# A change to a kernel

A Trainium2 kernel in raw Bass. Each change is traced through the code before it is run; then its result is given, and at the end why.

## The inputs

From the reference program:

~~~python
D_MODEL = 2048
BATCH = 1
SEQ = 256
DEPTH = 2
GRID_W = 64
CTX_LEN = 256
EPS = 1e-6
HEAD_DIM = 128
A_WIDTH = D_MODEL // 2
A_CH = 128
A_GROUPS = A_WIDTH // A_CH
CHUNK = 128
B_HEADS = (D_MODEL // 2) // HEAD_DIM
B_KV_HEADS = max(1, B_HEADS // 4)
B_GROUP = B_HEADS // B_KV_HEADS
B_Q_W = B_HEADS * HEAD_DIM
B_KV_W = B_KV_HEADS * HEAD_DIM
Q_BLOCK = 128
ROPE_THETA = 10000.0
AXIS_DIM = HEAD_DIM // 2
AB_SPLITS = (A_WIDTH, 2 * A_WIDTH, 3 * A_WIDTH, 3 * A_WIDTH + B_Q_W,
             3 * A_WIDTH + B_Q_W + B_KV_W, 3 * A_WIDTH + B_Q_W + 2 * B_KV_W)
AB_IN_W = 3 * A_WIDTH + 2 * B_Q_W + 2 * B_KV_W
AB_OUT_W = A_WIDTH + B_Q_W
DN_K_HEADS = D_MODEL // HEAD_DIM
DN_V_HEADS = 2 * DN_K_HEADS
DN_K_W = DN_K_HEADS * HEAD_DIM
DN_V_W = DN_V_HEADS * HEAD_DIM
DN_QKV_W = 2 * DN_K_W + DN_V_W
DN_IN_W = DN_QKV_W + DN_V_W + 4 * DN_V_HEADS
DN_CHUNK = 64
CONV_K = 5
kernel_name = 'hybrid_prefix_gmlp_gqa_gdn'
F32 = jnp.float32
_drawn_inputs = setup_inputs
def setup_inputs(seed: int = 0) -> dict:
    key = jax.random.key(seed)
    ks = jax.random.split(key, 20)
    n_even = (DEPTH + 1) // 2
    n_odd = DEPTH // 2
    def nrm(k, shape, scale):
        return jax.random.normal(k, shape, F32) * scale
    dt = jnp.exp(jax.random.uniform(ks[16], (n_odd, 2, DN_V_HEADS), F32,
                                    math.log(1e-3), math.log(1e-1)))
    return {
        'x': nrm(ks[0], (BATCH, SEQ, D_MODEL), 1.0),
        'c': nrm(ks[1], (BATCH, D_MODEL), 1.0),
        'ctx': nrm(ks[2], (BATCH, CTX_LEN, D_MODEL), 1.0),
        'c_ctx': nrm(ks[3], (D_MODEL,), 1.0),
        'norm_w': 1.0 + nrm(ks[4], (DEPTH, D_MODEL), 0.02),
        'ada_w': nrm(ks[5], (DEPTH, D_MODEL, 3 * D_MODEL), 0.5 * D_MODEL ** -0.5),
        'ada_b': nrm(ks[6], (DEPTH, 3 * D_MODEL), 0.02),
        'ab_w_in': nrm(ks[7], (n_even, D_MODEL, AB_IN_W), D_MODEL ** -0.5),
        'ab_w_out': nrm(ks[8], (n_even, AB_OUT_W, D_MODEL), AB_OUT_W ** -0.5),
        'sgu_w': nrm(ks[9], (n_even, A_GROUPS, CHUNK, CHUNK), CHUNK ** -0.5),
        'sgu_b': nrm(ks[10], (n_even, A_GROUPS, CHUNK), 0.02),
        'q_norm_w': 1.0 + nrm(ks[11], (n_even, HEAD_DIM), 0.02),
        'k_norm_w': 1.0 + nrm(ks[12], (n_even, HEAD_DIM), 0.02),
        'dn_w_in': nrm(ks[13], (n_odd, D_MODEL, DN_IN_W), D_MODEL ** -0.5),
        'dn_conv_w': nrm(ks[14], (n_odd, CONV_K, DN_QKV_W), CONV_K ** -0.5),
        'dn_a_log': jnp.log(jax.random.uniform(ks[15], (n_odd, 2, DN_V_HEADS), F32, 1.0, 16.0)),
        'dn_dt_bias': dt + jnp.log(-jnp.expm1(-dt)),
        'dn_norm_w': 1.0 + nrm(ks[17], (n_odd, HEAD_DIM), 0.02),
        'dn_w_out': nrm(ks[18], (n_odd, DN_V_W, D_MODEL), DN_V_W ** -0.5),
        'final_norm_w': 1.0 + nrm(ks[19], (D_MODEL,), 0.02),
    }
def setup_inputs(seed=0):
    import zlib
    import numpy as np
    out = dict(_drawn_inputs(seed))
    spreads = {}
    factors = {'norm_w': 7.126,
     'ada_b': 2.78,
     'sgu_b': 8.0,
     'q_norm_w': 8.0,
     'k_norm_w': 8.0,
     'dn_norm_w': 8.0,
     'final_norm_w': 2.912}
    for name, (base, spread) in spreads.items():
        noise = np.random.default_rng([zlib.crc32(name.encode()), seed]).standard_normal(out[name].shape)
        drawn = base * np.exp(spread * noise) if base else spread * noise
        out[name] = jnp.asarray(drawn.astype(out[name].dtype))
    for name, factor in factors.items():
        out[name] = (out[name] * factor).astype(out[name].dtype)
    return out
~~~

## The kernel

This version passes the check below. Parts that the changes do not touch are left out, as marked.

~~~python
from contextlib import ExitStack
import numpy as np
import concourse.bass as bass
from concourse import mybir
F32 = mybir.dt.float32
F32R = mybir.dt.float32r
U8 = mybir.dt.uint8
ALU = mybir.AluOpType
ACT = mybir.ActivationFunctionType
AX = mybir.AxisListType.X
P = 128
D = 2048
KT = D // P
SEG = 256
T = 2 * SEG
NT = T // P
# ... lines 17 to 22 left out
KH = D // HD
VH = 2 * KH
LEVELS = 7
B = 32
# ... lines 27 to 39 left out
def front_places():
    place, n = {}, 0
    def half(h):
# ... lines 43 to 74 left out
    for name, width in table:
# ... lines 76 to 80 left out
class Chain:
    def __init__(self, eng, sem):
        self.eng, self.sem, self.n = eng, sem, 0
    def link(self, ins):
        ins.then_inc(self.sem, 1)
        self.n += 1
        self.eng.wait_ge(self.sem, self.n)
def build(nc, xT, w_ada, w_in0, w_out0, w_in1, w_out1, small, mixc, sgu_b, masks, out, keep_x1, keep_g, keep_y):
    ctx = ExitStack()
    with ctx:
        def sb(name, shape, dt=F32):
            return ctx.enter_context(nc.sbuf_tensor(name, shape, dt))
        used = {}
        def sem(name):
            if name not in used:
                used[name] = ctx.enter_context(nc.semaphore(name))
            return used[name]
# ... lines 98 to 110 left out
        scope = ExitStack()
        count = [0]
        def cut(width, dt=F32):
            count[0] += 1
            return scope.enter_context(nc.sbuf_tensor(f"scratch{count[0]}", [P, width], dt))[:, :]
        ident = smc("ident")
# ... lines 117 to 159 left out
        scope.close()
# ... lines 161 to 168 left out
        so = cut(NT)
        rin = cut(NT)
# ... lines 171 to 196 stand in the diff
        qT = [cut(SEG), cut(SEG)]
        ktok = [cut(T), cut(T)]
# ... lines 199 to 206 left out
        b_fm, b_t, gts = vtok[0], [SR[n // 2][:, (n % 2) * SEG:(n % 2 + 1) * SEG] for n in range(6)], vtok[1][:, 0:SEG]
# ... lines 208 to 223 left out
        def CT(h, t):
            return CTb[h % 2][:, t * T:(t + 1) * T]
        def u4(ap):
            return ap.rearrange("p (u n) -> p u n", n=P)
        def q4(ap):
            return ap.rearrange("p (d v n) -> p d v n", v=2, n=P)
        def over4(ap):
            return ap.rearrange("p (o n) -> p o n", o=1).to_broadcast([P, 4, P])
        def each_v(ap):
# ... lines 233 to 238 stand in the diff
        PA, PB = pb[0], pb[1]
        base_bank = [pb[2 + g][:, :].rearrange("p (m s n) -> p m s n", s=2, n=B) for g in range(2)]
        block = ctx.enter_context(nc.Block())
# ... lines 242 to 255 left out
        def front_split_hi(eng, h):
            ring_wait(eng, "half", h)
            if h >= SPLIT:
                eng.wait_ge(sem("front_done"), h - SPLIT + 1)
            eng.activation(fh[h % SPLIT], ring[ring_slot("half", h)], ACT.Copy).then_inc(sem("front_hi"), 1)
        def front_split_lo(eng, h):
            eng.wait_ge(sem("front_hi"), h + 1)
            eng.tensor_tensor(fl[h % SPLIT], ring[ring_slot("half", h)], fh[h % SPLIT].bitcast(F32), ALU.subtract)\
# ... lines 264 to 291 left out
        def rear_split_hi(eng, s):
            eng.wait_ge(sem(f"rear_in{s % RAW}"), (s // RAW + 1) * 16)
            o = s - NDELTA
            if o >= 4:
                eng.wait_ge(sem("rear_done"), s - 3)
            elif o >= 2:
                eng.wait_ge(sem("ylo_ready"), KH)
            elif s >= 2:
                eng.wait_ge(sem("rear_done"), s - 1)
            eng.activation(buffers(s)[0], raw[:, s % RAW, :], ACT.Copy).then_inc(sem("rear_hi"), 1)
# ... lines 302 to 306 left out
        def _(sp):
# ... lines 308 to 345 left out
            sp.dma_start(keep_x1, xv[:, :, SEG:T]).then_inc(sem("x1_kept"), 16)
            for s in range(2, 10):
# ... lines 348 to 354 stand in the diff
                sp.dma_start(keep_y[0, h, :, :], yh.bitcast(F32)).then_inc(sem("y_kept"), 16)
                sp.dma_start(keep_y[1, h, :, :], yl.bitcast(F32)).then_inc(sem("y_kept"), 16)
            sp.wait_ge(sem("gt_copied"), 1)
            for t in range(NT):
                for dr in range(2):
                    p0 = (t % 2) * 2 * VH + dr * VH
                    dst = keep_g.rearrange("i (t d v n) -> i t d v n", t=NT, d=2, v=2)[:, t, dr, :, :]
# ... lines 362 to 364 left out
            for i in range(KH):
                base = 10 + 12 * i
# ... lines 367 to 405 left out
        def _(pe):
# ... lines 407 to 588 left out
            def v_quarter(h, v, q, bank):
                quarter(kqv_at(h) + 4 + 2 * v, q, bank[:, :], 0, T)
            def v_eighth(h, v, e, bank):
                s = kqv_at(h) + 4 + 2 * v + e // 4
                if e % 4 == 0:
                    wait_lo(pe, s)
                products(s, 2 * (e % 4), 2 * (e % 4) + 2, bank[:, :], 0, T, e == 0, e == 7)
            def z_eighth(h, q, bank):
                s = z_at(h) + q // 2
                if q % 2 == 0:
                    wait_lo(pe, s)
                w, r = buffers(s)
                for kk in range(2 * (q % 2), 2 * (q % 2) + 2):
                    k = (q // 2) * 4 + kk
                    wk, rk = w[:, kk * SEG:(kk + 1) * SEG], r[:, kk * SEG:(kk + 1) * SEG]
                    for tt in range(2):
                        ps = bank[:, tt * SEG:(tt + 1) * SEG]
                        t0 = SEG + tt * P
                        pe.matmul(ps, hhv[:, k, t0:t0 + P], wk, start=(k == 0 and tt == 0), stop=False)
                        pe.matmul(ps, hhv[:, k, t0:t0 + P], rk, start=False, stop=False)
                        done = pe.matmul(ps, hlv[:, k, t0:t0 + P], wk, start=False, stop=(k == KT - 1 and tt == 1))
                if q % 2:
                    done.then_inc(sem("rear_done"), 1)
# ... lines 612 to 653 left out
            def base(i, l):
                for g in range(2):
# ... lines 656 to 661 left out
                    for m in range(8):
                        k = 8 * g + m
                        for b in range(4):
                            bs = slice(b * B, (b + 1) * B)
# ... lines 666 to 736 stand in the diff
                    c = chunk(t, dr)
                    done = pe.matmul(pb[2][:, dr * SEG:(dr + 1) * SEG], kT[i % 2][:, c * P:(c + 1) * P],
                                     SR[t - 1][:, dr * SEG:(dr + 1) * SEG], start=True, stop=True)
                done.then_inc(sem("ks_made"), 1)
            def scan_vn(i, t):
                if t:
                    pe.wait_ge(sem("rr_ready"), 3 * i + t)
# ... lines 744 to 750 stand in the diff
                    rhs = RB[:, u * P:(u + 1) * P] if t else vtok[u % 2][:, c * P:(c + 1) * P]
                    done = pe.matmul(pb[3][:, u * P:(u + 1) * P], PF[t][:, u * P:(u + 1) * P], rhs,
                                     start=True, stop=True)
                done.then_inc(sem("vn_made"), 1)
            def scan_su(i, t):
                pe.wait_ge(sem("vk_ready"), 3 * i + t + 1)
                for dr in range(2):
                    c = chunk(t, dr)
                    done = pe.matmul(pb[4][:, dr * SEG:(dr + 1) * SEG], ktok[i % 2][:, c * P:(c + 1) * P],
                                     VK[:, dr * SEG:(dr + 1) * SEG], start=True, stop=True)
# ... lines 761 to 813 left out
            for j in range(2):
                done = pe.transpose(PA[:, j * P:(j + 1) * P], gcf[:, j * P:(j + 1) * P], ident)
# ... lines 816 to 819 left out
            v_quarter(0, 0, 0, pb[6])
            turn_k(0)
            v_quarter(0, 0, 1, pb[6])
            make_kk(0)
            v_quarter(0, 0, 2, pb[6])
            make_kq(0)
# ... lines 826 to 832 stand in the diff
                base(i, 0)
                if more:
# ... lines 835 to 859 left out
                if more:
                    k_quarter(n, 2, PA)
                else:
                    z_eighth(i, 3, PA)
                base(i, 4)
                if more:
                    k_quarter(n, 3, PA)
                    if i:
# ... lines 868 to 905 stand in the diff
                scan_vn(i, 0)
                if more:
                    v_quarter(n, 1, 1, PA)
                scan_su(i, 0)
                if more:
                    v_quarter(n, 1, 2, PA)
                scan_ks(i, 1)
                if more:
                    v_quarter(n, 1, 3, PA)
# ... lines 915 to 972 left out
        def _(act):
# ... lines 974 to 984 left out
            def norm_affine(layer, k):
# ... lines 986 to 995 left out
                act.activation(hhv[:, k, :], full, ACT.Copy).then_inc(sem("h_hi"), 1)
            def ada_rows(a, bank):
# ... lines 998 to 1000 left out
                act.activation(mrow[a % 2], bank[:, :], ACT.Copy).then_inc(sem("rows_ready"), 1)
# ... lines 1002 to 1030 left out
            def kv_copy(n):
                act.wait_ge(sem("front_done"), n + 3 if n < 2 else 2 * n + 2)
                dst = [kTa[:, 0:T], kTa[:, T:2 * T], a_vT, a_vn][n]
                act.activation(dst, pb[[0, 1, 6, 7][n]][:, :], ACT.Copy).then_inc(sem("kv_copied"), 1)
# ... lines 1035 to 1059 left out
            def pt_copy(n):
                for s, bank in enumerate((6, 3, 4)):
# ... lines 1062 to 1064 left out
                    act.activation(a_pt[:, s * T:(s + 1) * T], pb[bank][:, :], ACT.Copy).then_inc(sem("pt_copied"), 1)
# ... lines 1066 to 1070 left out
            for n in range(GROUPS):
# ... lines 1072 to 1088 left out
                act.activation(a_q, pb[0][:, :], ACT.Copy).then_inc(sem("q_copied"), 1)
# ... lines 1090 to 1095 left out
                act.activation(a_vT, pb[1][:, :], ACT.Copy).then_inc(sem("v_copied"), 1)
# ... lines 1097 to 1127 left out
            for k in range(KT):
                if k >= GROUPS:
                    act.wait_ge(sem("b_merged"), k - GROUPS + 1)
                act.activation(hhv[:, k, :], xv[:, k, :], ACT.Copy).then_inc(sem("merged_hi"), 1)
# ... lines 1132 to 1141 left out
            rear_split_hi(act, 0)
            rear_split_hi(act, 1)
# ... lines 1144 to 1147 left out
            act.wait_ge(sem("rear_done"), 2)
            act.activation(b_fm, PA[:, :], ACT.Copy).then_inc(sem("ba_copied"), 1)
# ... lines 1150 to 1156 stand in the diff
            act.activation(colv[:, BETA * 8:BETA * 8 + 8, :], b_t[4].rearrange("p (r h) -> p r h", h=VH),
                           ACT.Sigmoid).then_inc(sem("beta_ready"), 1)
            rear_split_hi(act, 4)
            act.wait_ge(sem("gt_made"), 1)
            act.activation(gts, PA[:, 0:SEG], ACT.Copy).then_inc(sem("gt_copied"), 1)
# ... lines 1162 to 1168 left out
            def decay_distance(h, t):
                act.wait_ge(sem(f"grow_in{h % 2}"), 16 * (h // 2 + 1))
                act.wait_ge(sem("cols_ready"), h + 1)
                for u in range(4):
                    us = slice(u * P, (u + 1) * P)
                    last = act.activation(CT(h, t)[:, us], CT(h, t)[:, us], ACT.Relu, scale=-1.0, bias=col(GC, h, t, u))
                last.then_inc(sem("e_min"), 1)
            def decay(h, t0=0, t1=NT):
                for t in range(t0, t1):
                    act.wait_ge(sem("e_min"), 4 * h + t + 1)
                    act.activation(CT(h, t), CT(h, t), ACT.Exp, scale=-1.0).then_inc(sem("e_exp"), 1)
# ... lines 1180 to 1189 left out
            def silu_z(h, bank):
# ... lines 1191 to 1193 left out
                act.activation(zs, bank[:, :], ACT.Silu).then_inc(sem("z_silu"), 1)
# ... lines 1195 to 1201 left out
            def inverse_root(h):
                act.wait_ge(sem("cf_ready"), h + 1)
                ch.link(act.activation(lnt[:, NT:2 * NT], den[h % 2], ACT.Ln))
                act.activation(invp, lnt[:, NT:2 * NT], ACT.Exp, scale=0.5).then_inc(sem("inv_ready"), 1)
            def output_root(h):
                act.wait_ge(sem("rin_ready"), h + 1)
                ch.link(act.activation(lnt[:, 0:NT], rin, ACT.Ln))
                act.activation(o_rstd, lnt[:, 0:NT], ACT.Exp, scale=-0.5).then_inc(sem("rstd_ready"), 1)
            def o_copy(h):
                act.wait_ge(sem("o_made"), h + 1)
                act.activation(ob, pb[7][:, :], ACT.Copy).then_inc(sem("o_copied"), 1)
# ... lines 1213 to 1217 left out
            def y_high(h, dst):
# ... lines 1219 to 1221 left out
                act.activation(dst, PB[:, :], ACT.Copy, scale=smc("o_w")).then_inc(sem("yhi_ready"), 1)
            def base_copy(i, l):
                for g in range(2):
                    act.wait_ge(sem("base_made"), 10 * i + 2 * l + g + 1)
                    act.wait_ge(sem("ut_made"), 12 * i + 2 * (l + 1) + g + 1)
                    s0 = 1 if l == 0 else 0
# ... lines 1228 to 1252 stand in the diff
            silu_q(0)
            keys(0)
            rear_split_hi(act, 8)
            inverse_root(0)
            for t in range(NT):
                decay_distance(0, t)
                decay(0, t, t + 1)
                if t == 0:
                    rear_split_hi(act, 9)
            rear_split_hi(act, 10)
# ... lines 1263 to 1265 left out
            for i in range(KH):
                n = i + 1
                more = n < KH
                base = 10 + 12 * i
# ... lines 1270 to 1289 left out
                if more:
                    rear_split_hi(act, base + 4)
                if not more:
                    rear_split_hi(act, base + 3)
                if i:
                    y_high(i - 1, yh)
                spread(i)
# ... lines 1297 to 1311 stand in the diff
                    rear_split_hi(act, base + 10)
                    rear_split_hi(act, base + 11)
                    rear_split_hi(act, base + 12)
                    silu_v(n, 1)
                    rear_split_hi(act, base + 13)
                    silu_z(i, PB)
                else:
                    silu_z(i, PA)
            rear_split_hi(act, NDELTA)
            rear_split_hi(act, NDELTA + 1)
# ... lines 1322 to 1339 left out
        def _(dve):
# ... lines 1341 to 1353 left out
            def affine(layer, k0, k1, added):
# ... lines 1355 to 1357 left out
                dve.scalar_tensor_tensor(out=affa[:, k0:k1, :], in0=mod[:, m + k0:m + k1, :], scalar=1.0,
                                         in1=nw.rearrange("p (k o) -> p k o", o=1).to_broadcast([P, k1 - k0, 2]),
                                         op0=ALU.add, op1=ALU.mult).then_inc(sem("aff_ready"), 1)
# ... lines 1361 to 1363 left out
            def norm_scale(layer, k):
# ... lines 1365 to 1367 left out
                ins = dve.tensor_tensor(norm_t(layer, k), xv[:, k, :], n_rinv, ALU.mult)
# ... lines 1369 to 1397 left out
            def rope(dst, turned, value, done):
                dve.wait_ge(sem(turned), value)
                ch.link(dve.tensor_tensor(a_rot, pb[4][:, 0:SEG], mc[:, MO["sin"][0]:MO["sin"][1]], ALU.mult))
                ch.link(dve.tensor_tensor(dst, dst, mc[:, MO["cos"][0]:MO["cos"][1]], ALU.mult))
                dve.tensor_tensor(dst, dst, a_rot, ALU.add).then_inc(sem(done), 1)
# ... lines 1403 to 1468 left out
            for t in range(KT):
                dve.wait_ge(sem("front_done"), HOUT + 2 * t + 2)
                for s in range(2):
                    sl = slice(s * SEG, (s + 1) * SEG)
                    dve.scalar_tensor_tensor(out=xv[:, t, sl], in0=pb[OBANK[t % 4]][:, sl],
                                             scalar=mod[:, 2 * KT + t, s:s + 1], in1=xres[:, t, sl],
                                             op0=ALU.mult, op1=ALU.add).then_inc(sem("x1_ready"), 1)
# ... lines 1476 to 1503 left out
            def conv_tap(dst, src, h, n, width, j):
# ... lines 1505 to 1514 left out
                ins = dve.scalar_tensor_tensor(out=o3[:, :, a:b], in0=i3[:, :, a + d:b + d], scalar=tap,
# ... lines 1516 to 1563 left out
            def level_mask(l):
                return LEVEL[:, l - 5, :, :].rearrange("p d (o n) -> p d o n", o=1).to_broadcast([P, 2, 2, P])
# ... lines 1566 to 1585 left out
            def tokens_v(h, v):
# ... lines 1587 to 1589 left out
                dve.tensor_tensor(u4(vtok[v]), u4(PB[:, :]), by, ALU.mult).then_inc(sem("vt_ready"), 1)
# ... lines 1591 to 1606 left out
            def root_argument(h):
                dve.wait_ge(sem("so_ready"), h + 1)
                dve.scalar_tensor_tensor(out=rin, in0=so, scalar=1.0 / HD, in1=epsq[h % 2], op0=ALU.mult,
                                         op1=ALU.add).then_inc(sem("rin_ready"), 1)
# ... lines 1611 to 1619 left out
            def y_low(h, dst, high):
                dve.wait_ge(sem("yhi_ready"), h + 1)
                dve.scalar_tensor_tensor(out=dst, in0=PB[:, :], scalar=smc("o_w"), in1=high.bitcast(F32),
                                         op0=ALU.mult, op1=ALU.subtract).then_inc(sem("ylo_ready"), 1)
            def turned(g):
                return UT[:, 2 * g * P:2 * (g + 1) * P].rearrange("p (m n) -> p m n", n=B)
            def masked(h, l, g):
                dve.wait_ge(sem("ut_made"), 12 * h + 2 * l + g + 1)
                dve.tensor_tensor(ZC[:, 8 * g:8 * g + 8, :].rearrange("p (t u) n -> p t u n", u=4),
                                  turned(g).rearrange("p (t u) n -> p t u n", u=4),
                                  SMALL[:, l, :, :, :].to_broadcast([P, 2, 4, B]), ALU.mult)\
                   .then_inc(sem("zc_ready"), 1)
# ... lines 1632 to 1637 stand in the diff
                for g in range(2):
                    dve.wait_ge(sem("base_made"), 10 * i + 2 * (l - 1) + g + 1)
                    dve.transpose(turned(g), base_bank[g][:, :, 1, :]).then_inc(sem("ut_made"), 1)
                for g in range(2):
                    masked(i, l, g)
            def turn_inverse(i):
# ... lines 1644 to 1668 stand in the diff
                    c = chunk(t, u // 2)
                    last = dve.scalar_tensor_tensor(
                        out=RB[:, u * P:(u + 1) * P], in0=pb[2][:, u * P:(u + 1) * P], scalar=col(NEGC, i, t, u),
                        in1=vtok[u % 2][:, c * P:(c + 1) * P], op0=ALU.mult, op1=ALU.add)
                last.then_inc(sem("rr_ready"), 1)
            def scan_vk(i, t):
                dve.wait_ge(sem("vn_made"), 4 * i + t + 1)
                dve.tensor_tensor(u4(VK), u4(pb[3][:, :]), coef(1, i, t), ALU.mult).then_inc(sem("vk_ready"), 1)
            def scan_vo(i, t):
                dve.wait_ge(sem("vn_made"), 4 * i + t + 1)
                dve.tensor_tensor(u4(VO[t]), u4(pb[3][:, :]), coef(0, i, t), ALU.mult).then_inc(sem("vo_ready"), 1)
            def scan_s(i, t):
                dve.wait_ge(sem("su_made"), 3 * i + t + 1)
                if t == 0:
                    dve.tensor_copy(SR[0], pb[4][:, :]).then_inc(sem("s_ready"), 1)
                    return
                dve.wait_ge(sem("s_ready"), 3 * i + t)
                for u in range(4):
                    us = slice(u * P, (u + 1) * P)
# ... lines 1688 to 1692 left out
            dve.tensor_tensor(b_t[3], pb[3][:, 0:SEG], flat(GC), ALU.subtract).then_inc(sem("gc_ready"), 1)
# ... lines 1694 to 1707 left out
            for t in (2, 3):
# ... lines 1709 to 1713 left out
                dve.tensor_tensor(u4(CT(0, t)), u4(CT(0, t)), coef(0, 0, t), ALU.mult).then_inc(sem("c_ready"), 1)
# ... lines 1715 to 1717 left out
            for i in range(KH):
                n = i + 1
                more = n < KH
# ... lines 1721 to 1729 left out
                if more:
# ... lines 1731 to 1734 left out
                    gate(i - 1)
                turn_level(i, 4)
# ... lines 1737 to 1753 stand in the diff
                if more:
                    conv_v(n, 0, PB, 3, 5)
                scan_s(i, 0)
                if not more:
# ... lines 1758 to 1760 left out
                if more:
                    conv_v(n, 1, PA, 0, 2)
# ... lines 1763 to 1782 left out
            for t in range(KT):
# ... lines 1784 to 1786 left out
                dve.scalar_tensor_tensor(out=x1[:, t, :], in0=(pb[2 + t % 2] if t else PA)[:, 0:SEG],
                                         scalar=mod[:, 5 * KT + t, 1:2], in1=x1[:, t, :],
                                         op0=ALU.mult, op1=ALU.add).then_inc(sem("x2_ready"), 1)
# ... lines 1790 to 1797 left out
        def _(pool):
            def add_squares(layer, k):
# ... lines 1800 to 1803 left out
                pool.tensor_tensor(n_acc, n_acc, n_sq[k % 2], ALU.add).then_inc(sem("n_added"), 1)
# ... lines 1805 to 1820 left out
            pch = Chain(pool, sem("pool_step"))
            M0 = smc("level0").rearrange("p (o u n) -> p o u n", o=1, n=B).to_broadcast([P, NT, 4, B])
            def coupling(h, t):
                pool.wait_ge(sem("e_exp"), 4 * h + t + 1)
                pool.wait_ge(sem("kk_read"), h + 1)
                pch.link(pool.tensor_tensor(q4(CT(h, t)), q4(CT(h, t)), each_v(KKM[:, 2 * t * P:2 * (t + 1) * P]),
                                            ALU.mult))
                pool.wait_ge(sem("cf_ready"), h + 1)
                pool.tensor_tensor(u4(CT(h, t)), u4(CT(h, t)), coef(0, h, t), ALU.mult).then_inc(sem("c_ready"), 1)
            def attention(h, t):
                pool.wait_ge(sem("e_exp"), 4 * h + t + 1)
# ... lines 1832 to 1844 stand in the diff
                    pool.wait_ge(sem("base_made"), 10 * h)
                    wait_lo(pool, 10 + 12 * (h - 1) + 7)
                for b in range(4):
                    bs = slice(b * B, (b + 1) * B)
                    eye = ident[bs, bs].rearrange("p (o n) -> p o n", o=1).to_broadcast([B, 4 * NT, B])
                    pch.link(pool.tensor_tensor(DU[bs, :, 1, :], eye, blocks(CTb[h % 2], b, 0, 4 * NT), ALU.subtract))
# ... lines 1851 to 1866 stand in the diff
            first_inverse(0)
            rear_split_lo(pool, 10)
            rear_split_lo(pool, 11)
# ... lines 1870 to 1882 stand in the diff
                    coupling(n, 0)
# ... lines 1884 to 1888 left out
                    rear_split_lo(pool, base + 7)
                    first_inverse(n)
                    for s in range(base + 8, base + 14):
                        rear_split_lo(pool, s)
            def add_final(k):
# ... lines 1894 to 1896 left out
                pool.tensor_tensor(f_acc, f_acc, f_sq[k % 2], ALU.add).then_inc(sem("n_added"), 1)
# ... lines 1898 to 1922 left out
def constants():
    r = np.arange(P)
    ident = np.eye(P, dtype=np.float32)
# ... lines 1926 to 1929 left out
    def turned(l):
        return np.tile(np.concatenate([l[:B, :B], l[:B, :B], l[:B, :B].T, l[:B, :B].T], 1), (P // B, 1))
# ... lines 1932 to 1944 left out
def kernel(x, c, ctx, c_ctx, norm_w, ada_w, ada_b, ab_w_in, ab_w_out, sgu_w, sgu_b, q_norm_w, k_norm_w,
# ... lines 1946 to 1949 left out
    ident, tri, masks, level0, cos, sin, rot = constants()
# ... lines 1951 to 1991 left out
~~~

## The check

Each version is built for the chip and then run in the instruction-level simulator with its race detector on. The run must end, and the outputs must be finite and agree with the reference within bounds. A version can fail by a data race, a semaphore race, a deadlock, NaN or inf, wrong values, a read of memory that it has not written, or a refusal by the build. The simulator fills memory that was never written with NaN and refuses most reads of bytes that still belong to an earlier tile.

## Change 1, to the kernel above

~~~diff
--- before.py
+++ after.py
@@ -171,26 +171,16 @@
         lnt = cut(2 * NT)
         o_rstd = cut(NT)
         invp = cut(NT)
-        identr = cut(P, F32R)
         CTb = [cut(NT * T), cut(NT * T)]
-        CR = [cut(T, F32R) for _ in range(NT)]
-        def shared(width, dt_a, dt_b):
-            names = []
-            for dt in (dt_a, dt_b):
-                part = ExitStack()
-                count[0] += 1
-                names.append(part.enter_context(nc.sbuf_tensor(f"scratch{count[0]}", [P, NT * width], dt))[:, :])
-                part.close()
-            scope.enter_context(nc.sbuf_tensor(f"room{count[0]}", [P, NT * width], F32))
-            return names
         def tiles(ap):
             return [ap[:, t * T:(t + 1) * T] for t in range(NT)]
-        DMall, PFall = shared(T, F32R, F32)
-        DTall, VNall = shared(T, F32R, F32)
-        ZTall, SRall = shared(T, F32R, F32)
-        DM, PF, DT, VN, ZT, SR = [tiles(ap) for ap in (DMall, PFall, DTall, VNall, ZTall, SRall)]
-        ZTX = cut(NT * T, F32R)
-        ZC = SR[0].rearrange("p (m n) -> p m n", n=B)
+        PFall, VNall, SRall = [cut(NT * T) for _ in range(3)]
+        PF, VN, SR = [tiles(ap) for ap in (PFall, VNall, SRall)]
+        PFm = PFall.rearrange("p (t d v n) -> p t d v n", d=2, v=2, n=P)
+        ZC = cut(NT * 4 * B).rearrange("p (m n) -> p m n", n=B)
+        GA = cut(8 * 2 * B).rearrange("p (t v n) -> p t v n", v=2, n=2 * B)
+        W5 = cut(8 * B).rearrange("p (t v n) -> p t v n", v=2, n=B)
+        W6 = cut(8 * 2 * B).rearrange("p (t v n) -> p t v n", v=2, n=2 * B)
         DU = cut(NT * 4 * 2 * B).rearrange("p (m s n) -> p m s n", s=2, n=B)
         RB, VK, VO, UT = SR[3], VN[0], {2: VN[1], 3: VN[2]}, VN[3]
         kT = [cut(T), cut(T)]
@@ -233,6 +223,18 @@
             return ap.rearrange("p (d o n) -> p d o n", o=1, n=P).to_broadcast([P, 2, 2, P])
         def blocks(ap, b, m0, m1):
             return ap[b * B:(b + 1) * B, :].rearrange("p (m n) -> p m n", n=P)[:, m0:m1, b * B:(b + 1) * B]
+        UTm = UT.rearrange("p (t d v n) -> p t d v n", d=2, v=2, n=B)
+        PAIRS = [(0, 0), (0, 1), (1, 0), (1, 1)]
+        def first(dr, half):
+            return 2 * half + dr
+        def last(dr, half):
+            return 2 * half + 1 - dr
+        def halfs(n):
+            return slice(2 * n * B, 2 * (n + 1) * B)
+        def small_bank(bank):
+            return bank[:, 0:8 * B].rearrange("p (t v n) -> p t v n", v=2, n=B)
+        def wide_bank(bank):
+            return bank[:, :].rearrange("p (t v n) -> p t v n", v=2, n=2 * B)
         def chunk(t, dr):
             return [0, 1, 2, 3][t] if dr == 0 else [1, 0, 3, 2][t]
         pb = [ctx.enter_context(nc.psum_tensor(f"bank{i}", [P, T], F32)) for i in range(8)]
@@ -348,7 +350,7 @@
                 rear_load(sp, s, w_in1[s, :, :])
             def grow_load(h):
                 if h >= 2:
-                    sp.wait_ge(sem("f_made"), 4 * (h - 1))
+                    sp.wait_ge(sem("w6_made"), h - 1)
                 sp.dma_start(CTb[h % 2], keep_g[h:h + 1, :].to_broadcast([P, NT * T])).then_inc(sem(f"grow_in{h % 2}"), 16)
             def y_store(h):
                 sp.wait_ge(sem("ylo_ready"), h + 1)
@@ -666,71 +668,63 @@
                             done = pe.matmul(base_bank[g][bs, m, s0:s1, :], ZC[bs, k, :], DU[bs, k, s0:s1, :],
                                              start=True, stop=True)
                     done.then_inc(sem("base_made"), 1)
-            def level_w(i, l, c0=0, c1=NT):
-                for c in range(c0, c1):
-                    n = 4 * (l - 5) + c
-                    if l == 5:
-                        pe.wait_ge(sem("cr_ready"), 4 * i + c + 1)
-                        pe.wait_ge(sem("dt5_act" if c // 2 else "dt5_dve"), i + 1)
-                        if c < 2:
-                            pe.wait_ge(sem("d5_ready"), 2 * i + c + 1)
-                    else:
-                        pe.wait_ge(sem("dt_ready"), 8 * i + n - 3)
-                    if n >= 2:
-                        pe.wait_ge(sem("zt_ready"), 8 * i + n - 1)
-                    rhs = ZTX[:, c * T:(c + 1) * T] if l == 5 else DT[c]
-                    for u in range(4):
-                        done = pe.matmul(pb[2 + c % 2][:, u * P:(u + 1) * P], CR[c][:, u * P:(u + 1) * P],
-                                         rhs[:, u * P:(u + 1) * P], start=True, stop=True)
-                    done.then_inc(sem("w_made"), 1)
-            def level_d(i, l, c0=0, c1=NT):
-                for c in range(c0, c1):
-                    n = 4 * (l - 5) + c
-                    pe.wait_ge(sem("zt_ready"), 8 * i + n + 1)
-                    if l == 5:
-                        pe.wait_ge(sem("d5_ready"), 2 * i + c // 2 + 1)
-                    else:
-                        pe.wait_ge(sem("d_ready"), 8 * i + n - 3)
-                    if n >= 2:
-                        pe.wait_ge(sem("d_ready"), 8 * i + n - 1)
-                        pe.wait_ge(sem("dt_ready"), 8 * i + n - 1)
-                    else:
+            def join_w5(i):
+                for g in range(2):
+                    pe.wait_ge(sem("ut_made"), 12 * i + 10 + g + 1)
+                    pe.wait_ge(sem("c_ready"), 4 * i + 2 * g + 2)
+                    if g == 0:
                         if i:
                             pe.wait_ge(sem("o_ready"), i)
                         else:
                             pe.wait_ge(sem("v_conv"), 2)
                         if i < KH - 1:
                             pe.wait_ge(sem("q_conv"), i + 2)
-                    for u in range(4):
-                        us = slice(u * P, (u + 1) * P)
-                        pe.matmul(pb[6 + c % 2][:, us], DM[c][:, us], ZT[c][:, us], start=True, stop=True)
-                    for u in range(4):
-                        us = slice(u * P, (u + 1) * P)
-                        done = pe.matmul(pb[4 + c % 2][:, us], ZT[c][:, us], DM[c][:, us], start=True, stop=True)
-                    done.then_inc(sem("dd_made"), 1)
-            def refine_f(i):
-                for c in range(NT):
-                    pe.wait_ge(sem("dt_ready"), 8 * i + 4 + c + 1)
-                    if c < 2:
-                        pe.wait_ge(sem("zt_ready"), 8 * i + 7 + c)
-                    else:
-                        pe.wait_ge(sem("r_ready"), 4 * i + c - 1)
-                    pe.matmul(pb[2 + c % 2][:, :], identr, DT[c], start=True, stop=False)
-                    for u in range(4):
-                        us = slice(u * P, (u + 1) * P)
-                        done = pe.matmul(pb[2 + c % 2][:, us], CT(i, c)[:, us], DT[c][:, us].bitcast(F32),
-                                         start=False, stop=(u == 3))
-                    done.then_inc(sem("f_made"), 1)
-            def refine_h(i):
-                for c in range(NT):
-                    pe.wait_ge(sem("r_ready"), 4 * i + c + 1)
-                    pe.wait_ge(sem("d_ready"), 8 * i + (7 + c if c < 2 else 4 + c + 1))
-                    if c >= 2:
-                        pe.wait_ge(sem("pf_ready"), 4 * i + c - 1)
-                    for u in range(4):
-                        us = slice(u * P, (u + 1) * P)
-                        done = pe.matmul(pb[4 + c % 2][:, us], ZT[c][:, us], DM[c][:, us], start=True, stop=True)
-                    done.then_inc(sem("h_made"), 1)
+                    for t in (2 * g, 2 * g + 1):
+                        for v in range(2):
+                            for dr, half in PAIRS:
+                                f, l = first(dr, half), last(dr, half)
+                                done = pe.matmul(small_bank(pb[5])[l * B:(l + 1) * B, t, v, :],
+                                                 CT(i, t)[f * B:(f + 1) * B, (2 * dr + v) * P + l * B:(2 * dr + v) * P + (l + 1) * B],
+                                                 UTm[f * B:(f + 1) * B, t, dr, v, :], start=True, stop=True)
+                done.then_inc(sem("w5_made"), 1)
+            def join_x5(i):
+                pe.wait_ge(sem("w5_ready"), i + 1)
+                pe.wait_ge(sem("d5_ready"), 2 * (i + 1))
+                for t in range(NT):
+                    for v in range(2):
+                        for dr, half in PAIRS:
+                            f, l = first(dr, half), last(dr, half)
+                            ls = slice(l * B, (l + 1) * B)
+                            pe.matmul(small_bank(pb[6])[f * B:(f + 1) * B, t, v, :], W5[ls, t, v, :],
+                                      PFm[ls, t, dr, v, ls], start=True, stop=True)
+                for t in range(NT):
+                    for v in range(2):
+                        for dr in range(2):
+                            l = last(dr, dr)
+                            ls = slice(l * B, (l + 1) * B)
+                            done = pe.matmul(small_bank(pb[7])[ls, t, v, :], PFm[ls, t, dr, v, ls], W5[ls, t, v, :],
+                                             start=True, stop=True)
+                done.then_inc(sem("x5_made"), 1)
+            def join_w6(i):
+                pe.wait_ge(sem("x5_ready"), i + 1)
+                pe.wait_ge(sem("ga_ready"), i + 1)
+                for t in range(NT):
+                    for v in range(2):
+                        for dr in range(2):
+                            fs, ls = halfs(dr), halfs(1 - dr)
+                            c0 = (2 * dr + v) * P + ls.start
+                            done = pe.matmul(wide_bank(pb[4])[ls, t, v, :], CT(i, t)[fs, c0:c0 + 2 * B],
+                                             GA[fs, t, v, :], start=True, stop=True)
+                done.then_inc(sem("w6_made"), 1)
+            def join_x6(i):
+                pe.wait_ge(sem("w6_ready"), i + 1)
+                for t in range(NT):
+                    for v in range(2):
+                        for dr in range(2):
+                            fs, ls = halfs(dr), halfs(1 - dr)
+                            done = pe.matmul(wide_bank(pb[5])[fs, t, v, :], W6[ls, t, v, :], PFm[ls, t, dr, v, ls],
+                                             start=True, stop=True)
+                done.then_inc(sem("x6_made"), 1)
             def scan_ks(i, t):
                 pe.wait_ge(sem("s_ready"), 3 * i + t)
                 for dr in range(2):
@@ -744,7 +738,7 @@
                     if t == 3:
                         pe.wait_ge(sem("vo_ready"), 2 * i + 1)
                 else:
-                    pe.wait_ge(sem("pf_ready"), 4 * (i + 1))
+                    pe.wait_ge(sem("pf_ready"), 2 * (i + 1))
                     pe.wait_ge(sem("vt_ready"), 2 * (i + 1))
                 for u in range(4):
                     c = chunk(t, u // 2)
@@ -826,7 +820,6 @@
             v_quarter(0, 0, 3, pb[6])
             for q in range(4):
                 v_quarter(0, 1, q, pb[7])
-            pe.wait_ge(sem("identr_ready"), 1)
             for i in range(KH):
                 n = i + 1
                 more = n < KH
@@ -868,38 +861,30 @@
                         pe.wait_ge(sem("ylo_ready"), i)
                     else:
                         pe.wait_ge(sem("vt_ready"), 2)
-                    v_quarter(n, 0, 0, PB)
-                else:
-                    z_eighth(i, 4, PA)
-                    z_eighth(i, 5, PA)
-                if more:
-                    level_w(i, 5, 0, 2)
+                    v_eighth(n, 0, 0, PB)
+                    v_eighth(n, 0, 1, PB)
+                    join_w5(i)
                     v_eighth(n, 0, 2, PB)
-                    level_w(i, 5, 2, 4)
-                    level_d(i, 5, 0, 2)
                     v_eighth(n, 0, 3, PB)
-                    level_d(i, 5, 2, 4)
+                    join_x5(i)
                     v_eighth(n, 0, 4, PB)
-                    level_w(i, 6, 0, 2)
                     turn_k(n)
-                    level_w(i, 6, 2, 4)
                     v_eighth(n, 0, 5, PB)
+                    join_w6(i)
                     make_kk(n)
-                    level_d(i, 6, 0, 2)
                     v_eighth(n, 0, 6, PB)
-                    level_d(i, 6, 2, 4)
-                    refine_f(i)
+                    join_x6(i)
                     make_kq(n)
                     v_eighth(n, 0, 7, PB)
                 else:
-                    level_w(i, 5)
-                    level_d(i, 5)
+                    z_eighth(i, 4, PA)
+                    join_w5(i)
+                    z_eighth(i, 5, PA)
+                    join_x5(i)
                     z_eighth(i, 6, PA)
-                    level_w(i, 6)
+                    join_w6(i)
                     z_eighth(i, 7, PA)
-                    level_d(i, 6)
-                    refine_f(i)
-                refine_h(i)
+                    join_x6(i)
                 if more:
                     pe.wait_ge(sem("kq_read"), n + 1)
                     v_quarter(n, 1, 0, PA)
@@ -1150,7 +1135,6 @@
             act.activation(b_t[5][:, 0:2 * VH], smc("a_log"), ACT.Exp)
             rear_split_hi(act, 2)
             rear_split_hi(act, 3)
-            act.activation(identr, ident, ACT.Copy).then_inc(sem("identr_ready"), 1)
             act.wait_ge(sem("ba_split"), 1)
             ch.link(act.activation(b_t[2], b_t[1], ACT.Exp, scale=-1.0))
             act.activation(b_t[3], b_t[2], ACT.Ln, bias=1.0).then_inc(sem("soft_ready"), 1)
@@ -1228,25 +1212,37 @@
                     act.activation(DU[:, 8 * g:8 * g + 8, s0:2, :], base_bank[g][:, :, s0:2, :], ACT.Copy)\
                        .then_inc(sem("du_ready"), 1)
             def spread(i):
-                turned = UT[:, 2 * P:4 * P].rearrange("p (m n) -> p m n", n=B)
-                act.wait_ge(sem("dm_zero"), NT * (i + 1))
+                if i:
+                    act.wait_ge(sem("vn_made"), 4 * i)
+                else:
+                    act.wait_ge(sem("pf_zero"), 1)
                 for g in range(2):
                     act.wait_ge(sem("base_made"), 10 * i + 8 + g + 1)
-                    act.wait_ge(sem("ut_made"), 12 * i + 10 + g + 1)
                     for b in range(4):
-                        last = act.activation(blocks(DMall, b, 8 * g, 8 * g + 8),
+                        last = act.activation(blocks(PFall, b, 8 * g, 8 * g + 8),
                                               base_bank[g][b * B:(b + 1) * B, :, 0, :], ACT.Copy)
                     last.then_inc(sem("d5_ready"), 1)
-                    if g == 0:
-                        act.wait_ge(sem("ut_made"), 12 * i + 10 + 2)
-                        for b in range(4):
-                            last = act.activation(blocks(ZTX, b, 8, 16), turned[b * B:(b + 1) * B, :, :], ACT.Copy)
-                        last.then_inc(sem("dt5_act"), 1)
-            def evict(i, l):
-                for c in range(NT):
-                    act.wait_ge(sem("dd_made"), 8 * i + 4 * (l - 5) + c + 1)
-                    act.activation(DT[c], pb[6 + c % 2][:, :], ACT.Copy).then_inc(sem("dt_ready"), 1)
-                    act.activation(DM[c], pb[4 + c % 2][:, :], ACT.Copy).then_inc(sem("d_ready"), 1)
+            def place_x5(i):
+                act.wait_ge(sem("x5_made"), i + 1)
+                act.wait_ge(sem("ga_ready"), i + 1)
+                for dr in range(2):
+                    l, f = last(dr, dr), first(dr, dr)
+                    c0 = (f % 2) * B
+                    act.activation(GA[l * B:(l + 1) * B, :, :, c0:c0 + B],
+                                   small_bank(pb[7])[l * B:(l + 1) * B, :, :, :], ACT.Copy)
+                for dr, half in PAIRS:
+                    l, f = last(dr, half), first(dr, half)
+                    done = act.activation(PFm[f * B:(f + 1) * B, :, dr, :, l * B:(l + 1) * B],
+                                          small_bank(pb[6])[f * B:(f + 1) * B, :, :, :], ACT.Copy)
+                done.then_inc(sem("x5_ready"), 1)
+            def take_w6(i):
+                act.wait_ge(sem("w6_made"), i + 1)
+                act.activation(W6.rearrange("p t v n -> p (t v n)"), pb[4][:, :], ACT.Copy, scale=-1.0)\
+                   .then_inc(sem("w6_ready"), 1)
+            def place_x6(i):
+                act.wait_ge(sem("x6_made"), i + 1)
+                act.activation(PFm[halfs(0), :, 0, :, halfs(1)], wide_bank(pb[5])[halfs(0), :, :, :], ACT.Copy)\
+                   .then_inc(sem("pf_ready"), 1)
             rear_split_hi(act, 6)
             silu_k(0)
             rear_split_hi(act, 7)
@@ -1297,15 +1293,17 @@
                 if more:
                     rear_split_hi(act, base + 5)
                     silu_q(n)
-                evict(i, 5)
+                place_x5(i)
                 if more:
                     silu_k(n)
                     keys(n)
                     rear_split_hi(act, base + 6)
-                evict(i, 6)
+                take_w6(i)
+                if more:
+                    rear_split_hi(act, base + 7)
+                place_x6(i)
                 if more:
                     inverse_root(n)
-                    rear_split_hi(act, base + 7)
                     rear_split_hi(act, base + 8)
                     silu_v(n, 0)
                     rear_split_hi(act, base + 9)
@@ -1632,6 +1630,9 @@
             def turn_first(h, g):
                 if g == 0:
                     dve.wait_ge(sem("u0_ready"), h + 1)
+                    if h:
+                        dve.wait_ge(sem("w5_made"), h)
+                        dve.wait_ge(sem("ga_ready"), h)
                 dve.transpose(turned(g), DU[:, 8 * g:8 * g + 8, 1, :]).then_inc(sem("ut_made"), 1)
                 masked(h, 0, g)
             def turn_level(i, l):
@@ -1644,25 +1645,14 @@
                 for g in range(2):
                     dve.wait_ge(sem("base_made"), 10 * i + 8 + g + 1)
                     dve.transpose(turned(g), base_bank[g][:, :, 0, :]).then_inc(sem("ut_made"), 1)
-                dve.wait_ge(sem("ut_made"), 12 * i + 10 + 1)
-                for b in range(4):
-                    last = dve.tensor_copy(blocks(ZTX, b, 0, 8), turned(0)[b * B:(b + 1) * B, :, :])
-                last.then_inc(sem("dt5_dve"), 1)
-            def level_z(i, l):
-                for c in range(NT):
-                    dve.wait_ge(sem("w_made"), 8 * i + 4 * (l - 5) + c + 1)
-                    dve.tensor_tensor(q4(ZT[c]), q4(pb[2 + c % 2][:, :]), level_mask(l), ALU.mult)\
-                       .then_inc(sem("zt_ready"), 1)
-            def refine_r(i):
-                for c in range(NT):
-                    dve.wait_ge(sem("f_made"), 4 * i + c + 1)
-                    dve.tensor_tensor(u4(ZT[c]), over4(ident), u4(pb[2 + c % 2][:, :]), ALU.subtract)\
-                       .then_inc(sem("r_ready"), 1)
-            def refine_p(i):
-                for c in range(NT):
-                    dve.wait_ge(sem("h_made"), 4 * i + c + 1)
-                    dve.tensor_tensor(PF[c], DM[c].bitcast(F32), pb[4 + c % 2][:, :], ALU.add)\
-                       .then_inc(sem("pf_ready"), 1)
+            def take_w5(i):
+                dve.wait_ge(sem("w5_made"), i + 1)
+                dve.tensor_scalar(W5.rearrange("p t v n -> p (t v n)"), pb[5][:, 0:SEG], -1.0, None, ALU.mult)\
+                   .then_inc(sem("w5_ready"), 1)
+            def place_x6(i):
+                dve.wait_ge(sem("x6_made"), i + 1)
+                dve.tensor_copy(PFm[halfs(1), :, 1, :, halfs(0)], wide_bank(pb[5])[halfs(1), :, :, :])\
+                   .then_inc(sem("pf_ready"), 1)
             def scan_r(i, t):
                 dve.wait_ge(sem("ks_made"), 3 * i + t)
                 for u in range(4):
@@ -1737,17 +1727,14 @@
                 if i:
                     y_low(i - 1, yl, yh)
                 turn_inverse(i)
-                level_z(i, 5)
+                take_w5(i)
                 if more:
                     conv_k(n, PA)
-                level_z(i, 6)
-                if more:
                     coefficients(n)
                     read_kk(n)
-                refine_r(i)
+                place_x6(i)
                 if more:
                     read_kq(n)
-                refine_p(i)
                 if more:
                     conv_v(n, 0, PB, 0, 3)
                 scan_vk(i, 0)
@@ -1832,13 +1819,17 @@
                 pool.wait_ge(sem("kq_read"), h + 1)
                 pool.tensor_tensor(q4(attn[h % 2][t - 2]), q4(CT(h, t)), each_v(KQM[:, 2 * (t - 2) * P:2 * (t - 1) * P]),
                                    ALU.mult).then_inc(sem("at_ready"), 1)
-            def complement(h):
-                for t in range(NT):
-                    pool.wait_ge(sem("c_ready"), 4 * h + t + 1)
-                    if h:
-                        pool.wait_ge(sem("w_made"), 8 * h - 3 + t)
-                    pool.tensor_tensor(u4(CR[t]), over4(ident), u4(CT(h, t)), ALU.subtract)\
-                        .then_inc(sem("cr_ready"), 1)
+            def diagonal(h):
+                pool.wait_ge(sem("ut_made"), 12 * h + 12)
+                if h:
+                    pool.wait_ge(sem("w6_made"), h)
+                else:
+                    pool.wait_ge(sem("pf_zero"), 1)
+                for b in range(4):
+                    c0 = (b % 2) * B
+                    last = pool.tensor_copy(GA[b * B:(b + 1) * B, :, :, c0:c0 + B],
+                                            UTm[b * B:(b + 1) * B, :, b // 2, :, :])
+                last.then_inc(sem("ga_ready"), 1)
             def first_inverse(h):
                 pool.wait_ge(sem("c_ready"), 4 * (h + 1))
                 if h:
@@ -1851,16 +1842,11 @@
                 pool.tensor_tensor(DU[:, :, 0, :].rearrange("p (t u) n -> p t u n", u=4),
                                    DU[:, :, 1, :].rearrange("p (t u) n -> p t u n", u=4), M0, ALU.mult)\
                     .then_inc(sem("u0_ready"), 1)
-            def clear(i):
-                if i:
-                    pool.wait_ge(sem("vn_made"), 4 * i)
-                for t in range(NT):
-                    pool.memset(DM[t].bitcast(F32), 0.0).then_inc(sem("dm_zero"), 1)
             for s in range(2, 9):
                 rear_split_lo(pool, s)
                 if s == 3:
-                    pch.link(pool.memset(ZTX.bitcast(F32), 0.0))
-                    clear(0)
+                    pch.link(pool.memset(GA.rearrange("p t v n -> p (t v n)"), 0.0))
+                    pool.memset(PFall, 0.0).then_inc(sem("pf_zero"), 1)
             coupling(0, 0)
             rear_split_lo(pool, 9)
             coupling(0, 1)
@@ -1870,13 +1856,11 @@
             for i in range(KH):
                 n = i + 1
                 base = 10 + 12 * i
-                if i:
-                    clear(i)
                 rear_split_lo(pool, base + 2)
                 rear_split_lo(pool, base + 3)
                 if n < KH:
                     rear_split_lo(pool, base + 4)
-                complement(i)
+                diagonal(i)
                 if n < KH:
                     rear_split_lo(pool, base + 5)
                     rear_split_lo(pool, base + 6)
~~~

### Trace

1. Hunks in order.
- Allocation: drops identr, CR, ZTX and the shared F32R aliases. PFall, VNall, SRall become plain F32 cuts of 2048 columns. New: ZC (512), GA (512), W5 (256), W6 (512), view PFm.
- Helpers: UTm, PAIRS, first, last, halfs, small_bank, wide_bank.
- grow_load: waits w6_made >= h-1 instead of f_made.
- PE: level_w, level_d, refine_f, refine_h are replaced by join_w5 (pb[5]), join_x5 (pb[6], pb[7]), join_w6 (pb[4]), join_x6 (pb[5]).
- scan_vn: pf_ready target 2(i+1).
- The identr_ready wait goes; the PE loop is reordered.
- ACT: identr copy goes; spread writes PFall; place_x5, take_w6, place_x6 added; loop reordered.
- DVE: turn_first gains w5_made and ga_ready waits; take_w5, place_x6 replace level_z, refine_r, refine_p.
- Pool: diagonal replaces complement; clear goes; GA and PFall zeroed once (pf_zero).

2. Space and shapes. CR (2048), ZTX (2048) and identr (128) go; 1792 columns are added, so SBUF shrinks. UT is 512 = 4·2·2·32, small_bank 256 = 4·2·32, wide_bank 512 = 4·2·64. GA, W5, W6 match. The `last` assigned inside spread and diagonal is local to those functions, so place_x5 should still see the helper; a rebinding of `last` directly in the ACT body would sit in lines left out.

3. Tile positions in join_w5. first = 2·half+dr, last = 2·half+1−dr. PAIRS give (f,l) = (0,1), (2,3), (1,0), (3,2). Each matmul reads `CT(i, t)[f*B:(f+1)*B, ...]` and `UTm[f*B:(f+1)*B, ...]` and writes `small_bank(pb[5])[l*B:(l+1)*B, t, v, :]`. Row tile is f, column tile is l, all at multiples of 32, which is legal. Question: do different row tiles write the same bank and quadrant? Row tile 0 always writes quadrant 1, tile 2 quadrant 3, tile 1 quadrant 0, tile 3 quadrant 2. Four row tiles share pb[5] with no semaphore between them, but each keeps one quadrant. The Trainium skill, PSUM — Partial Sum Buffer, gives two statements: the vendor guide says different row tiles must not use one bank at once, and the measured error is for one bank and one quadrant. The bank-wide wording is not met; the measured condition is avoided, since the map f→l is one to one.

4. The other joins. join_x5 into pb[6]: rows ls, output quadrant f, the inverse bijection. Into pb[7]: last(0,0)=1, last(1,1)=2, rows ls to quadrant ls. join_w6: dr=0 rows 0–63 write partitions 64–127 of pb[4], dr=1 the reverse. join_x6: the mirror into pb[5]. No quadrant is written by two row tiles inside one join. Across joins, pb[5] quadrant 0 is written by row tile 1 in join_w5 and by rows 64–127 in join_x6; x6 waits w6_ready ← w6_made ← x5_ready ← x5_made ← w5_ready, which follows take_w5's read of pb[5]. All matmuls have `start=True, stop=True`, so nothing accumulates and cleared bits lose nothing.

5. Two engines on pb[5]. After x6_made, ACT place_x6 reads `halfs(0)` (partitions 0–63) and DVE place_x6 reads `halfs(1)` (64–127), unordered. Same bank, quadrants 0–1 against 2–3; the same page reports different quadrants of one bank running clean for such pairs. Their PFm writes are on disjoint partitions. Both were written by join_x6: all t, v, 512 columns per half.

6. Counts. w5_made, w5_ready, x5_made, x5_ready, ga_ready, w6_made, w6_ready, x6_made: one per head, target i+1. d5_ready: 2 per head, target 2(i+1). pf_ready: ACT +1 and DVE +1 per head; target 2, 4, … 32. Can head i+1 fill head i's count? Its increments need x6_made i+2, issued on PE after scan_vn(i,0) has passed the wait, so only the two of head i can reach 2(i+1). ut_made: 12 per head, turn_inverse gives 12i+11 and 12i+12; i=0 waits 11, 12; i=15 waits 191, 192. c_ready 4i+2, 4i+4 cover t=0,1 and t=2,3 for the heads after head 0.

7. Deadlock. join_w5(i) needs turn_inverse(i), ahead of take_w5 on DVE. join_x5 needs spread(i), ahead of place_x5 on ACT. place_x5 needs diagonal(i), which sits on Pool after rear_split_lo(base+4) and waits only on ut_made and w6_made i (pf_zero at head 0). turn_k(n) needs silu_k(n), which ACT runs after place_x5, and beside diagonal(i) place_x5 needs only join_x5, issued before turn_k. rear_split_hi(base+7) waits rear_done >= base+4. In v_eighth s = kqv_at+4+e//4; first_inverse waits slot base+7 of the previous head and Pool runs base+8.. afterwards, while v_eighth 0–3 ending before join_x5 finish slot base+4 or +5 on the printed numbering; kqv_at is left out. Either way that work precedes join_x6. inverse_root(n) after place_x6: DVE coefficients(n) precedes it; the consumer of inv_ready is left out. No printed cycle.

8. First writers. PFall: memset then pf_zero, spread(0) waits it. Later heads: spread waits `vn_made >= 4*i`, the last read of PF by scan_vn. Each head rewrites the same blocks (diagonals, (f,l) blocks, half blocks); the rest stay zero, as PFall no longer aliases DM. GA: memset linked by pch, diagonal(0) follows. diagonal writes quadrant b, columns (b%2)·32; place_x5 writes quadrant 1 columns 0–31 (dr=0) and quadrant 2 columns 32–63 (dr=1), the other halves. The remaining two blocks stay zero. pb[7] quadrants 1 and 2 are the ones written and read. W5 reads all four quadrants of pb[5][:, 0:256], all written. ZC now has its own bytes, written by masked before base.

9. Reuse across heads. GA: diagonal(h) waits w6_made h; place_x5 waits ga_ready. UT: read by join_w5 and diagonal, overwritten by turn_first(h+1) after `w5_made >= h+1` and `ga_ready >= h+1`. turn_inverse's write of UT after masked reads is unchanged. W5: take_w5(i+1) follows w5_made i+2, after x5_made of head i through PE's later waits. W6 likewise through x6_made and pf_ready. CTb: the last PE read is join_w6(h−2), count h−1, matching grow_load. PFm: place_x5 writes off-diagonal blocks after x5_made; join_x6 reads PFm after w6_ready, which follows x5_ready. x5_ready rides only the last ACT copy; ACT is a strict FIFO queue and the copies touch disjoint bytes.

10. Removed waits. The o_ready, v_conv and q_conv guards for pb[4] to pb[7] move to join_w5, earlier than join_x5. pb[4] in join_w6(i): scan_s(i−1) reads precede turn_inverse(i) on DVE, whose ut_made join_w5 waits. scan_su(i,0) into pb[4] follows pf_ready, after take_w6. pb[2], pb[3]: spread's reads end at d5_ready, which join_x5 waits before scan_vn and scan_ks. Next use of pb[6], pb[7] follows x5_ready; of pb[5], pf_ready. The banks of make_kk, make_kq and turn_k are left out.

11. Values. W5 = −(C_flᵀ·Dᵀ_f), x5 = W5ᵀ·D_l = −D_f·C_fl·D_l at block (f,l): the block-triangular inverse. The pb[7] product is its transpose, placed at (l,f) in GA only for half = dr, the half that join_w6 uses as fs. Level 6 repeats the formula at 64. UTm direction b//2 equals dr for fs = halfs(dr). The refinement step goes, but the F32R operands go with it.

12. Weighing. No printed line gives a certain fault. The riskiest new access is the unsynchronised writing of one PSUM bank by several row tiles in the joins, closed by `f, l = first(dr, half), last(dr, half)` keeping each row tile in its own quadrant; a bank-wide reading would make it a race. Next is accuracy without refinement. The forecast is a pass.

Verdict before the run: it passes the check (chance of passing: 57 in 100).

### Result

The version failed with a data race.

~~~text
PsumBankConflict: PSUM bank conflict (core 0): Activation READ(bank2) and the earlier DVE READ(bank2) both use PSUM bank 2, partitions 0-31, and nothing orders them: the earlier instruction is DVE instruction #461 and engine Activation is only synchronized with DVE instructions through #459.
Prior Instruction I-25504 : DVE StreamTranspose wait:S[base_made]>=9 out=[dt.float32@scratch62_set+1536:[[2048, 128], [1, 256]]] in=[dt.float32@bank2_set:[[512, 128], [64, 8], [1, 32]]]  update:S[ut_made]++1
Current Instruction I-22085 : ACT Activation wait:S[base_made]>=9 out=[dt.float32@scratch61_set:[[2048, 32], [128, 8], [1, 32]]] in=[dt.float32@bank2_set:[[512, 32], [64, 8], [1, 32]], 0, 1, 0] func=ActivationFunctionType.Copy 
~~~

## Trying a fix

The message names two readers of bank 2, partitions 0-31: the DVE StreamTranspose, instruction #461, and an Activation copy. Both carry `wait:S[base_made]>=9`, which is `10 * i + 8 + g + 1` for head 0, g = 0. The first is `dve.transpose(turned(g), base_bank[g][:, :, 0, :])` in `turn_inverse`, the second the block copy in `spread`, now into `PFall`. Once PE posts 9, both may start; Activation is synchronized with DVE only through #459. The old `spread` also waited for `ut_made` at `12 * i + 10 + g + 1`, posted by that transpose. The change deleted this wait with the UT copies, though it also kept the readers apart; bank 3 lost it too at g = 1. A repair must order the two reads per group. Restoring the wait in `spread` leaves `turn_inverse` first, as `join_w5` needs. The printed `place_x6` readers of `pb[5]` use different quadrants.

~~~diff
--- before.py
+++ after.py
@@ -1219,4 +1219,5 @@
                 for g in range(2):
                     act.wait_ge(sem("base_made"), 10 * i + 8 + g + 1)
+                    act.wait_ge(sem("ut_made"), 12 * i + 10 + g + 1)
                     for b in range(4):
                         last = act.activation(blocks(PFall, b, 8 * g, 8 * g + 8),
~~~

The two transposes raise `ut_made` to 11 and 12 for head 0, so each Activation copy now starts after the DVE has left its bank, for every head. No cycle arises: `turn_inverse` waits for `base_made`, and the `y_low` before it needs only `y_high`, which precedes `spread`. The count is the one used before the change. The remaining risk is a second fault in the new joins, their left-out bank neighbours, or accuracy without refinement; a pass is somewhat more likely. Chance of passing: 66 in 100.

The patched version failed with a data race.

~~~text
RaceCondition: Serialization hazard (Pool instruction with Q7 core 2 reading SBUF partitions 32-47 then Pool instruction with Q7 core 0 reading SBUF partitions 32-47): the earlier instruction is Pool instruction #197 and engine Pool is only synchronized with Pool instructions through #196 when the current instruction issues; two Q7 cores both reading, or both writing, the same 16 SBUF partitions at the same time can corrupt data and hang the Pool engine (seen on trn2 hardware). Make the Pool engine wait for the earlier instruction's completion before it issues the current one.
Earlier instruction:
I-28905 :  PL TensorTensor wait:S[rear_hi]>=15 out=[dt.float32r@wl_set:[[2048, 128], [1, 1024]]] in=[dt.float32@raw_set+2048:[[4096, 128], [1, 1024]], dt.float32@wh_set:[[2048, 128], [1, 1024]]] op=AluOpType.subtract  update:S[rear_lo]++1
Current instruction:
[cut]
~~~

### A second try, on top of the first

The PSUM conflict is gone; it hid a second fault. The current instruction is cut from the message. The earlier one, Pool #197, is the split with `rear_hi` 15, so slot 14, `base + 4` of head 0. It covers 128 partitions, core 2 on 32-47. `diagonal(0)` follows. Its b = 1 copy starts at partition 32, giving core 0 the same 32-47; most likely this is the cut instruction. No wait of Pool covers #197: `complement`, which the change replaced, used full-height operands. The other direction is open too: after the copies at partitions 32, 64 and 96, `rear_split_lo(pool, base + 5)` runs full height. A repair that keeps these copies on Pool must complete the last split before the copies at partitions 32, 64 and 96, and those copies before the full-height Pool work after them. `first_inverse` does this with `wait_lo` and `pch.link`; the last head's split is `base + 3`.

~~~diff
--- before.py
+++ after.py
@@ -1823,4 +1823,5 @@
             def diagonal(h):
                 pool.wait_ge(sem("ut_made"), 12 * h + 12)
+                wait_lo(pool, 10 + 12 * h + (4 if h < KH - 1 else 3))
                 if h:
                     pool.wait_ge(sem("w6_made"), h)
@@ -1831,5 +1832,8 @@
                     last = pool.tensor_copy(GA[b * B:(b + 1) * B, :, :, c0:c0 + B],
                                             UTm[b * B:(b + 1) * B, :, b // 2, :, :])
+                    if b < 3:
+                        pch.link(last)
                 last.then_inc(sem("ga_ready"), 1)
+                pool.wait_ge(sem("ga_ready"), h + 1)
             def first_inverse(h):
                 pool.wait_ge(sem("c_ready"), 4 * (h + 1))
~~~

Pool now waits for its own last split, completes three copies through the chain and the fourth through `ga_ready`, so neither direction of the core hazard remains. Each wait is for earlier Pool work, so no cycle arises, and `ga_ready` still rises once per head. It rests on the left-out `wait_lo` counting slots as `first_inverse` uses it. Further faults in the new joins or their bank neighbours, or in accuracy, may still be hidden; a pass is the likelier result. Chance of passing: 66 in 100.

The patched version passed the check.

The passing run confirms both repairs together; the second hunks were not tested apart, and the patched version was not run on a chip. The patch cures both faults. Linking the four GA copies to each other is more than needed: their partitions are disjoint. That `wait_lo` counts slots, and what the cut instruction was, were guesses at unseen text.

## Why change 1 failed

By the Trainium skill, PSUM — Partial Sum Buffer, two engines on one bank and quadrant collide, read against read included. Before the change, the wait on `ut_made` in `spread` kept these readers apart. On a chip such overlap would end with status 1004 and mostly return wrong data (not run).

The second rule: Pool counts its cores from the operand's start partition. Two cores both reading, or both writing, the same 16 partitions can corrupt data and hang Pool, so a completion wait or an explicit drain must separate them.

The trace in hindsight. Step 10, "Removed waits", left out the line `- act.wait_ge(sem("ut_made"), 12 * i + 10 + g + 1)` in `spread`; step 1 had reduced that hunk to "spread writes PFall". For those banks step 10 said only "pb[2], pb[3]: spread's reads end at d5_ready", which checks the next writer and not the other reader.

The deleted wait looks like a data wait for the removed `ZTX` copy, but it stood before the PSUM read, and that copy had its own wait, `12 * i + 10 + 2`. Step 5 applied the two-reader test to pb[5] and never to pb[2] or pb[3].

Steps 8 and 9 followed the bytes of GA and UT through `diagonal`, but not which Pool core serves each 32-partition copy beside the full-height splits before and after it. Step 7 also gives a wrong count: it has `rear_split_hi(base+7)` wait for `rear_done` at `base+4`. That slot comes before `NDELTA`, so the printed branch waits for `s - 1`, which is `base + 6`. The step's deadlock argument was not made for that wait, although the patched version ends without a deadlock.

Step 12's "No printed line gives a certain fault" is false: the two PSUM reads are unordered on every head. Its main suspect, several row tiles writing one bank in the joins, stands in the patched version, which passes the check; it was not run on a chip.

To carry over. When a change deletes a wait that stands before a PSUM read, list every other engine that reads or writes that bank and quadrant and check what still orders them. ScalarE and VectorE reads of it that are released by the same semaphore value can collide even though neither writes. When a change puts Pool instructions with different start partitions next to each other, recount which core serves each 16 partitions and check for a completion wait between them.
